# A change to a kernel

A Trainium2 kernel in raw Bass. Each change is traced through the code before it is run; then its result is given, and at the end why.

## The inputs

From the reference program:

~~~python
D_MODEL = 1024
BATCH = 1
SEQ = 1024
DEPTH = 1
CHUNK = 64
Q_BLOCK = 128
D_MIX = D_MODEL
LRU_WIDTH = D_MIX // 2
LRU_BLOCKS = 8
LRU_BLOCK_W = LRU_WIDTH // LRU_BLOCKS
CONV_W = 4
LRU_C = 8.0
ATT_WIDTH = D_MIX - LRU_WIDTH
N_HEADS = 4
HEAD_DIM = ATT_WIDTH // (2 * N_HEADS)
V_DIM = 2 * HEAD_DIM
IN_COLS = 2 * LRU_WIDTH + 3 * ATT_WIDTH
N_GROUPS = 4
EXPERTS_PER_GROUP = 4
N_EXPERTS = N_GROUPS * EXPERTS_PER_GROUP
TOP_K_IN_GROUP = 2
D_EXPERT = D_MODEL // 2
EPS = 1e-6
NEG_BIG = -1e30
kernel_name = "hybrid_rglru_diffattn_hiermoe"
_drawn_inputs = setup_inputs
def setup_inputs(seed: int = 0) -> dict:
    key = jax.random.key(seed)
    ks = jax.random.split(key, 32)
    f32 = jnp.float32
    L = DEPTH
    def nrm(k, shape, std):
        return std * jax.random.normal(k, shape, f32)
    u = jax.random.uniform(ks[9], (L, LRU_WIDTH), f32, 0.9, 0.999)
    sig = u ** (1.0 / LRU_C)
    lru_lambda = jnp.log(sig) - jnp.log1p(-sig)
    return {
        'x': nrm(ks[0], (BATCH, SEQ, D_MODEL), 1.0),
        'norm1_g': 1.0 + nrm(ks[1], (L, D_MODEL), 0.02),
        'w_in': nrm(ks[2], (L, D_MODEL, IN_COLS), D_MODEL ** -0.5),
        'conv_w': nrm(ks[3], (L, CONV_W, LRU_WIDTH), CONV_W ** -0.5),
        'conv_b': nrm(ks[4], (L, LRU_WIDTH), 0.01),
        'w_gate_a': nrm(ks[5], (L, LRU_BLOCKS, LRU_BLOCK_W, LRU_BLOCK_W), LRU_BLOCK_W ** -0.5),
        'b_gate_a': nrm(ks[6], (L, LRU_WIDTH), 0.01),
        'w_gate_x': nrm(ks[7], (L, LRU_BLOCKS, LRU_BLOCK_W, LRU_BLOCK_W), LRU_BLOCK_W ** -0.5),
        'b_gate_x': nrm(ks[8], (L, LRU_WIDTH), 0.01),
        'lru_lambda': lru_lambda,
        'lru_out_g': 1.0 + nrm(ks[10], (L, LRU_WIDTH), 0.02),
        'q_norm_g': 1.0 + nrm(ks[11], (L, HEAD_DIM), 0.02),
        'k_norm_g': 1.0 + nrm(ks[12], (L, HEAD_DIM), 0.02),
        'lambda_q1': nrm(ks[13], (L, HEAD_DIM), 0.1),
        'lambda_k1': nrm(ks[14], (L, HEAD_DIM), 0.1),
        'lambda_q2': nrm(ks[15], (L, HEAD_DIM), 0.1),
        'lambda_k2': nrm(ks[16], (L, HEAD_DIM), 0.1),
        'sub_norm_g': 1.0 + nrm(ks[17], (L, V_DIM), 0.02),
        'w_out': nrm(ks[18], (L, D_MIX, D_MODEL), D_MIX ** -0.5),
        'norm2_g': 1.0 + nrm(ks[19], (L, D_MODEL), 0.02),
        'w_router_group': nrm(ks[20], (L, D_MODEL, N_GROUPS), D_MODEL ** -0.5),
        'b_router_group': nrm(ks[21], (L, N_GROUPS), 0.01),
        'w_router_expert': nrm(ks[22], (L, N_GROUPS, D_MODEL, EXPERTS_PER_GROUP), D_MODEL ** -0.5),
        'b_router_expert': nrm(ks[23], (L, N_GROUPS, EXPERTS_PER_GROUP), 0.01),
        'w_expert_gate': nrm(ks[24], (L, N_EXPERTS, D_MODEL, D_EXPERT), D_MODEL ** -0.5),
        'w_expert_up': nrm(ks[25], (L, N_EXPERTS, D_MODEL, D_EXPERT), D_MODEL ** -0.5),
        'w_expert_down': nrm(ks[26], (L, N_EXPERTS, D_EXPERT, D_MODEL), D_EXPERT ** -0.5),
    }
def setup_inputs(seed=0):
    import zlib
    import numpy as np
    out = dict(_drawn_inputs(seed))
    spreads = {}
    factors = {'b_gate_a': 8.0,
     'b_gate_x': 8.0,
     'q_norm_g': 3.499,
     'k_norm_g': 3.623,
     'sub_norm_g': 3.729,
     'norm2_g': 2.805,
     'b_router_group': 23.797,
     'b_router_expert': 8.0}
    for name, (base, spread) in spreads.items():
        noise = np.random.default_rng([zlib.crc32(name.encode()), seed]).standard_normal(out[name].shape)
        drawn = base * np.exp(spread * noise) if base else spread * noise
        out[name] = __import__('jax').numpy.asarray(drawn.astype(out[name].dtype))
    for name, factor in factors.items():
        out[name] = (out[name] * factor).astype(out[name].dtype)
    return out
~~~

## The kernel

This version passes the check below. Parts that the changes do not touch are left out, as marked.

~~~python
import math
from contextlib import ExitStack
import concourse.bass as bass
from concourse import mybir
F32 = mybir.dt.float32
U32 = mybir.dt.uint32
I32 = mybir.dt.int32
ALU = mybir.AluOpType
ACT = mybir.ActivationFunctionType
AX = mybir.AxisListType
P = 128
EPS = 1e-6
NEG_BIG = -1e30
LAMBDA_INIT = 0.8 - 0.6 * math.exp(-0.3 * 0)
LRU_C = 8.0
CHUNK = 64
def build_block(nc, x, norm1_g, w_in, conv_w, conv_b, w_gate_a, b_gate_a, w_gate_x, b_gate_x,
                lru_lambda, lru_out_g, q_norm_g, k_norm_g, lambda_q1, lambda_k1, lambda_q2, lambda_k2,
                sub_norm_g, w_out, norm2_g, w_router_group, b_router_group, w_router_expert,
                b_router_expert, w_expert_gate, w_expert_up, w_expert_down, out, hn2_dram):
    T, D = x.shape[1], x.shape[2]
    NB = T // P
    KD = D // P
    NG, EPG = b_router_expert.shape[1], b_router_expert.shape[2]
    NE = NG * EPG
    DE = w_expert_gate.shape[3]
    KE = DE // P
    HALF = 512
    NM = 4
    HD = q_norm_g.shape[1]
    NR = NG + NG * EPG
    MAX_TILES = NE + (2 * T - NE) // P
    LIST = MAX_TILES + 1
    RING = 8
    assert D == 1024 and T == 1024 and NM * P == 512 and DE == HALF and LIST <= 32
    BASE = 16512
    used = {}
    def at(name, word, shape, dt=F32):
        n = 1
        for s in shape[1:]:
            n *= s
        used[name] = (word, word + n)
        assert BASE + 4 * (word + n) <= nc.sbuf_usable_end, name
        return nc.alloc_sbuf_tensor_at(name, shape, dt, offset=BASE + 4 * word)
    A0 = 0
    A1 = A0 + 2 * KD * T
    A2 = A1 + 4112 + 8192
    A3 = A2 + 5 * 4096
# ... lines 49 to 51 left out
    XW = 3 + T
# ... lines 53 to 78 left out
    h = at("h", A0, [P, 2, D])
    hn2 = at("hn2", A0 + 2048, [P, 2, D])
    hn2T = at("hn2T", A0 + 4096, [P, 2, KD, P])
    rc = [A0 + 12800]
    def route(name, shape, dt=F32):
        n = 1
        for s in shape[1:]:
            n *= s
        t = at(name, rc[0], shape, dt)
        rc[0] += (n + 7) // 8 * 8
        assert rc[0] <= A1
        return t
    upper = route("upper", [P, P])
    iota_row = route("iota_row", [P, P])
# ... lines 93 to 104 left out
    tincl = route("tincl", [P, NE + 1])
    slotm, stmp2 = route("slotm", [P, NB, NE]), route("stmp2", [P, NB, NE])
    slot, srow, scol = (route(f"slot{j}", [P, 2, NB]) for j in range(3))
    slot_i, srow_i, scol_i = (route(f"sloti{j}", [P, 2, NB], I32) for j in range(3))
    lrow = route("lrow", [P, 2, P])
    lval = route("lval", [P, 2, 2, 32])
    tcmp = route("tcmp", [P, 32, NE])
    texp = route("texp", [P, 32])
    lemp = route("lemp", [P, 32])
    wg = at("wg", A1, [P, KD, DE])
    wu = at("wu", A1 + 4096, [P, KD, DE])
    wd = at("wd", A1 + 8192, [P, KE, D])
    xg = at("xg", A0 + 8192, [P, D])
    xT = at("xT", A0 + 9216, [P, KD, P])
    sil = at("sil", A0 + 10240, [P, DE])
    hid = at("hid", A0 + 10752, [P, DE])
    hT = at("hT", A0 + 11264, [P, KE, P])
    ysb = at("ysb", A0 + 11776, [P, D])
    c = [A4]
    def const(name, shape, dt=F32):
        n = 1
        for s in shape[1:]:
            n *= s
        t = at(name, c[0], shape, dt)
        c[0] += (n + 7) // 8 * 8
        return t
# ... lines 131 to 135 left out
    NV = 39
    vc = const("vc", [P, 40])
    CW, CB, BA, BX, LAM, LG, QG, KG, SG = 0, 16, 20, 24, 28, 32, 36, 37, 38
# ... lines 139 to 155 left out
    ltok = const("ltok", [P, 32])
    lgate = const("lgate", [P, 32])
    tiles_i = const("tiles_i", [P, NE + 1], I32)
    texp_i = const("texp_i", [P, 32], I32)
    idx_g = const("idx_g", [P, 2], U32)
    idx_s = const("idx_s", [P, 2], U32)
    gcol = const("gcol", [P, 2])
    ps = nc.alloc_psum_tensor("ps", [P, 8, HALF], F32)
    xT_ps = ps[:, 2:4, :].rearrange("p a n -> p (a n)")
    y_ps = ps[:, 4:6, :].rearrange("p a n -> p (a n)")
    with ExitStack() as ctx:
        def sem(name):
            return ctx.enter_context(nc.semaphore(name))
# ... lines 169 to 224 left out
        op_done = sem("op_done")
        h_ready = sem("h_ready")
# ... lines 227 to 231 left out
        pad_stored = sem("pad_stored")
# ... lines 233 to 241 left out
        list_operands = sem("list_operands")
        list_mm = sem("list_mm")
        lists_ready = sem("lists_ready")
        we_landed = [sem(f"we_landed{i}") for i in range(6)]
        gather_index = sem("gather_index")
        gathered = sem("gathered")
        scatter_index = sem("scatter_index")
        scattered = sem("scattered")
        gate_done = sem("gate_done")
        up_done = sem("up_done")
        sil_ready = sem("sil_ready")
        hid_ready = sem("hid_ready")
        mxt_done = sem("mxt_done")
        mxt_evac = sem("mxt_evac")
        ht_done = sem("ht_done")
        ht_evac = sem("ht_evac")
        y_done = sem("y_done")
        gcol_ready = sem("gcol_ready")
        y_ready = sem("y_ready")
        NI = NM * NB
# ... lines 262 to 268 left out
        tpos = {s: n for n, s in enumerate(tslots)}
        def unit_columns(u):
            order = [0, 1, 2, 3, 4]
            return (order[u // NM] * NM + u % NM) * P
        def weights_of(e):
            kh, fh = KD // 2, KE // 2
            for w, t in ((w_expert_gate, wg), (w_expert_up, wu)):
                for s in range(2):
                    yield t[:, s * kh:(s + 1) * kh, :], \
                        w[0, e, s * kh * P:(s + 1) * kh * P, :].rearrange("(k p) n -> p k n", p=P)
            for s in range(2):
                yield wd[:, s * fh:(s + 1) * fh, :], \
                    w_expert_down[0, e, s * fh * P:(s + 1) * fh * P, :].rearrange("(k p) n -> p k n", p=P)
        def weights_of_dynamic(e):
            kh, fh = KD // 2, KE // 2
            for w, t in ((w_expert_gate, wg), (w_expert_up, wu)):
                for s in range(2):
                    yield t[:, s * kh:(s + 1) * kh, :], \
                        w[0, bass.ds(e, 1), s * kh * P:(s + 1) * kh * P, :].rearrange(
                            "o (k p) n -> p (o k) n", p=P)
            for s in range(2):
                yield wd[:, s * fh:(s + 1) * fh, :], \
                    w_expert_down[0, bass.ds(e, 1), s * fh * P:(s + 1) * fh * P, :].rearrange(
                        "o (k p) n -> p (o k) n", p=P)
        block = ctx.enter_context(nc.Block())
        @block.sync
        def _(sp_):
            def load_unit(u):
                if u >= RING:
                    sp_.wait_ge(group_done, 2 * (u - RING) + 2)
                sp_.dma_start(ring[:, u % RING, :, :],
                              w_in[0, :, unit_columns(u):unit_columns(u) + P]
                              .rearrange("(k p) n -> p k n", p=P)).then_inc(w_landed[u % RING], 16)
            for b in range(NB):
                if b >= 2:
                    sp_.wait_ge(hn_transposed, b - 1)
                sp_.dma_start(xs[:, b % 2, :], x[0, b * P:(b + 1) * P, :]).then_inc(x_landed[b % 2], 16)
                if b >= 2:
                    load_unit(b - 2)
            for u in range(NB - 2, 5 * NM):
                load_unit(u)
            sp_.wait_ge(lru_ready, NM)
            sp_.wait_ge(y_norm_mm, 2)
            sp_.dma_start(wout[:, :, :], w_out[0].rearrange("(k p) n -> p k n", p=P)).then_inc(wout_landed, 16)
            sp_.dma_start(wr[:, :, 0:NG], w_router_group[0].rearrange("(k p) n -> p k n", p=P)).then_inc(wout_landed, 16)
            for gq in range(NG):
                sp_.dma_start(wr[:, :, NG + gq * EPG:NG + (gq + 1) * EPG],
                              w_router_expert[0, gq].rearrange("(k p) n -> p k n", p=P)).then_inc(wout_landed, 16)
            sp_.dma_start(g2b[:, :], norm2_g.to_broadcast([P, D])).then_inc(wout_landed, 16)
            for b in range(2):
                sp_.dma_start(xr[:, b, :], x[0, b * P:(b + 1) * P, :]).then_inc(xr_landed[b], 16)
            sp_.wait_ge(pv_done, NI)
            for n, (dst, src) in enumerate(weights_of(0)):
                sp_.dma_start(dst, src).then_inc(we_landed[n], 16)
            sp_.wait_ge(pad_ready, 1)
            sp_.dma_start(hn2_dram[T:T + P, :], ysb[:, :]).then_inc(pad_stored, 16)
            for b in range(NB):
                sp_.wait_ge(h_ready, b + 1)
                sp_.dma_start(out[b * P:(b + 1) * P, :], h[:, b % 2, :]).then_inc(h_stored[b % 2], 16)
                if b + 2 < NB:
                    sp_.dma_start(xr[:, b % 2, :], x[0, (b + 2) * P:(b + 3) * P, :]).then_inc(xr_landed[b % 2], 16)
                sp_.wait_ge(hn2_ready, b + 1)
                sp_.dma_start(hn2_dram[b * P:(b + 1) * P, :], hn2[:, b % 2, :]).then_inc(hn2_stored[b % 2], 16)
            sp_.wait_ge(lists_ready, 1)
            with sp_.Fori(1, NE) as e:
                tiles_before = sp_.value_load(tiles_i[0:1, bass.ds(e - 1, 1)], min_val=1, max_val=MAX_TILES)
                for n, (dst, src) in enumerate(weights_of_dynamic(e)):
                    sp_.wait_ge((gate_done, up_done, y_done)[n // 2], tiles_before)
                    sp_.dma_start(dst, src).then_inc(we_landed[n], 16)
            for n in range(6):
                sp_.wait_ge(we_landed[n], 16 * NE)
        @block.gpsimd
        def _(pool):
            n = [0]
            def step(ins):
                n[0] += 1
                ins.then_inc(pool_seq, 1)
                pool.wait_ge(pool_seq, n[0])
            step(nc.gpsimd.memset(ident[:], 0.0))
            step(nc.gpsimd.memset(eps[:], EPS))
# ... lines 349 to 354 left out
            step(nc.gpsimd.memset(phalf[:], -0.5))
            nc.gpsimd.memset(bd[:], 0.0).then_inc(consts_built, 1)
            pool.wait_ge(group_done, 5 * NB)
            step(nc.gpsimd.iota(ndt[:], pattern=[[-1, T]], base=T - P, channel_multiplier=1,
                                allow_small_or_imprecise_dtypes=True))
            step(nc.gpsimd.tensor_scalar(nd[:], ndt[:], -1.0, None, ALU.mult))
            nc.gpsimd.memset(qz[:], 0.0).then_inc(nd_ready, 1)
            pool.wait_ge(nd_ready, 1)
            for hh in range(NM):
                if hh >= 2:
# ... lines 365 to 378 left out
            pool.wait_ge(pad_ready, 1)
            pool.dma_start(out[T:T + P, :], ysb[:, :]).then_inc(scattered, 16)
            pool.wait_ge(t_done, len(tslots))
            step(nc.gpsimd.memset(upper[:], 1.0))
            step(nc.gpsimd.affine_select(out=upper[:], in_=upper[:], compare_op=ALU.is_gt, fill=0.0,
# ... lines 384 to 390 left out
            for b in range(2):
                pool.wait_ge(hn2_stored[b], 16 * NB // 2)
                pool.wait_ge(h_stored[b], 16 * NB // 2)
            pool.wait_ge(pad_stored, 16)
            pool.wait_ge(scattered, 16)
            pool.wait_ge(lists_ready, 1)
            nt = pool.value_load(tiles_i[0:1, NE:NE + 1], min_val=NE, max_val=MAX_TILES)
            def gather():
                nc.gpsimd.indirect_dma_start(
                    out=xg[:], out_offset=None, in_=hn2_dram,
                    in_offset=bass.IndirectOffsetOnAxis(ap=idx_g[:, 0:1], axis=0)).then_inc(gathered, 16)
            step(nc.gpsimd.tensor_copy(idx_g[:, 0:1], ltok[:, 0:1]))
            gather()
            with pool.Fori(0, nt) as g:
                pool.wait_ge(mxt_done, g + 1)
                nc.gpsimd.tensor_copy(idx_g[:, 0:1], ltok[:, bass.ds(g + 1, 1)]).then_inc(gather_index, 1)
                pool.wait_ge(lists_ready, 1)
                pool.wait_ge(gather_index, g + 1)
                gather()
                pool.wait_ge(scattered, g * 16 + 16)
                nc.gpsimd.tensor_copy(idx_s[:, 0:1], ltok[:, bass.ds(g, 1)]).then_inc(scatter_index, 1)
                pool.wait_ge(lists_ready, 1)
                pool.wait_ge(scatter_index, g + 1)
                pool.wait_ge(y_ready, g + 1)
                nc.gpsimd.indirect_dma_start(
                    out=out, out_offset=bass.IndirectOffsetOnAxis(ap=idx_s[:, 0:1], axis=0),
                    in_=ysb[:], in_offset=None, compute_op=ALU.add).then_inc(scattered, 16)
            pool.wait_ge(scattered, nt * 16 + 16)
            pool.wait_ge(gathered, nt * 16 + 16)
        @block.scalar
        def _(act):
            n = [0]
            def step(ins):
                n[0] += 1
                ins.then_inc(act_seq, 1)
                act.wait_ge(act_seq, n[0])
            A = nc.scalar.activation
# ... lines 428 to 432 left out
            for src, row, cnt in vrows:
                act.dma_start(vrow[row:row + cnt, :], src).then_inc(vec_landed, 16)
                nvec += 16
            for src, row in ((q_norm_g, QG), (k_norm_g, KG)):
                for s in range(2):
                    act.dma_start(vrow[row:row + 1, s * HD:(s + 1) * HD], src).then_inc(vec_landed, 16)
                    nvec += 16
            for j, src in enumerate((lambda_q1, lambda_k1, lambda_q2, lambda_k2)):
                act.dma_start(lamv[:, j, :], src.to_broadcast([P, HD])).then_inc(bcast_landed, 16)
            act.dma_start(g1b[:, :], norm1_g.to_broadcast([P, D])).then_inc(g1_landed, 16)
            act.wait_ge(consts_built, 1)
            for gi, src in enumerate((w_gate_a, w_gate_x)):
# ... lines 445 to 514 left out
            for t in range(NI + 3):
# ... lines 516 to 522 left out
                for kind, tt in ((kd, tt) for kd, tt in tslots
# ... lines 524 to 528 left out
                    if kind == "w":
                        w = P * (tt % NB + 1)
                        if tt >= 2:
                            act.wait_ge(pv_done, tt - 1)
                        A(wT[:, tt % 2, 0:w], src[:, 0:w], ACT.Copy).then_inc(t_evac, 1)
                    else:
                        A(yatt[:, tt, :], src, ACT.Copy, scale=lams[:, 6:7]).then_inc(t_evac, 1)
            for b in range(NB + 1):
                if b < NB:
                    act.wait_ge(h_ready, b + 1)
                    step(A(junk[:], h[:, b % 2, :], ACT.Square, accum_out=ss[:, b:b + 1]))
                    A(ss[:, b:b + 1], ss[:, b:b + 1], ACT.Sqrt, scale=1.0 / D, bias=eps[:, 0:1]).then_inc(h_rms, 1)
                if b >= 1:
                    bb = b - 1
                    act.wait_ge(xt2_done, bb + 1)
                    if bb >= 2:
                        act.wait_ge(r_done, bb - 1)
                    A(hn2T[:, bb % 2, :, :], ps[:, 4:6, :].rearrange("p a (k n) -> p (a k) n", n=P), ACT.Copy).then_inc(xt2_evac, 1)
            act.wait_ge(route_max, 1)
            step(A(gexp[:], gexp[:], ACT.Exp))
            A(edif[:], edif[:], ACT.Exp).then_inc(route_exp, 1)
            act.wait_ge(lists_ready, 1)
            nt = act.value_load(tiles_i[0:1, NE:NE + 1], min_val=NE, max_val=MAX_TILES)
            act.wait_ge(mxt_done, 1)
            A(xT[:, :, :].rearrange("p k n -> p (k n)"), xT_ps, ACT.Copy).then_inc(mxt_evac, 1)
            with act.Fori(0, nt) as g:
                act.wait_ge(gate_done, g + 1)
                A(sil[:], ps[:, 0, :], ACT.Silu).then_inc(sil_ready, 1)
                act.wait_ge(mxt_done, g + 2)
                A(xT[:, :, :].rearrange("p k n -> p (k n)"), xT_ps, ACT.Copy).then_inc(mxt_evac, 1)
                act.wait_ge(ht_done, g + 1)
                A(hT[:, :, :].rearrange("p k n -> p (k n)"), ps[:, 6, :], ACT.Copy).then_inc(ht_evac, 1)
        @block.vector
        def _(dve):
            n = [0]
            V = nc.vector
            def step(ins):
                n[0] += 1
                ins.then_inc(dve_seq, 1)
                dve.wait_ge(dve_seq, n[0])
# ... lines 569 to 571 left out
            for hh in range(NM):
                step(V.tensor_scalar(qgh[:, hh:hh + 1], vc[:, QG:QG + 1], HD ** -0.5 / slope[hh], None, ALU.mult))
            V.tensor_scalar(lams[:, 6:7], vc[:, SG:SG + 1], 1.0 - LAMBDA_INIT, None, ALU.mult).then_inc(vec_ready, 1)
            dve.wait_ge(vec_ready, 1)
            dve.wait_ge(bcast_landed, 64)
# ... lines 577 to 714 left out
            def first_max(onehot, values, top, free, cnt):
                step(V.tensor_reduce(out=top, in_=values, axis=AX.X, op=ALU.max))
                step(V.tensor_tensor(onehot, values, top.unsqueeze(2).to_broadcast([P, NB, cnt]), ALU.is_equal))
                step(V.tensor_scalar(free, onehot[:, :, 0], -1.0, 1.0, ALU.mult, ALU.add))
                for j in range(1, cnt):
                    step(V.tensor_tensor(onehot[:, :, j], onehot[:, :, j], free, ALU.mult))
                    if j < cnt - 1:
                        step(V.tensor_tensor(free, free, onehot[:, :, j], ALU.subtract))
# ... lines 723 to 779 left out
                                     ALU.is_equal, ALU.mult))
                V.tensor_scalar(lval[:, jj, 1, :], iota_row[:, 0:32], scol[:, jj, b:b + 1], gates[:, jj, b:b + 1],
                                ALU.is_equal, ALU.mult).then_inc(list_operands, 1)
            step(V.tensor_tensor(tcmp[:], iota_row[:, 0:32].unsqueeze(2).to_broadcast([P, 32, NE]),
                                 tincl[:, 0:NE].unsqueeze(1).to_broadcast([P, 32, NE]), ALU.is_ge))
            step(V.tensor_reduce(out=texp[:], in_=tcmp[:], axis=AX.X, op=ALU.add))
            step(V.tensor_copy(texp_i[:], texp[:]))
            dve.wait_ge(list_mm, 2 * NB)
            step(V.tensor_copy(ltok[:], ps[:, 2, 0:32]))
            step(V.tensor_copy(lgate[:], ps[:, 2, 32:64]))
            step(V.tensor_scalar(lemp[:], ltok[:], 0.0, 1.0, ALU.is_equal, ALU.mult))
            step(V.scalar_tensor_tensor(out=ltok[:], in0=ltok[:], scalar=-1.0, in1=lemp[:], op0=ALU.add, op1=ALU.add))
            step(V.tensor_tensor(lemp[:], lemp[:], pad1[:], ALU.mult))
            V.tensor_tensor(ltok[:], ltok[:], lemp[:], ALU.add).then_inc(lists_ready, 1)
            dve.wait_ge(lists_ready, 1)
            nt = dve.value_load(tiles_i[0:1, NE:NE + 1], min_val=NE, max_val=MAX_TILES)
            dve.wait_ge(pad_stored, 16)
            dve.wait_ge(scattered, 16)
            with dve.Fori(0, nt) as g:
                V.tensor_copy(gcol[:, 0:1], lgate[:, bass.ds(g, 1)]).then_inc(gcol_ready, 1)
                dve.wait_ge(sil_ready, g + 1)
                dve.wait_ge(up_done, g + 1)
                V.tensor_tensor(hid[:], ps[:, 1, :], sil[:], ALU.mult).then_inc(hid_ready, 1)
                dve.wait_ge(gcol_ready, g + 1)
                dve.wait_ge(y_done, g + 1)
                dve.wait_ge(scattered, g * 16 + 16)
                V.tensor_scalar(ysb[:], y_ps, gcol[:, 0:1], None, ALU.mult).then_inc(y_ready, 1)
                dve.wait_ge(y_ready, g + 1)
        @block.tensor
        def _(pe):
            mm_, tr = nc.tensor.matmul, nc.tensor.transpose
# ... lines 811 to 813 left out
            for b in range(NB):
# ... lines 815 to 818 left out
                for kk in range(KD):
                    last = tr(ps[:, 2 * (b % 2) + kk // 4, kk % 4 * P:(kk % 4 + 1) * P],
                              xs[:, b % 2, kk * P:(kk + 1) * P], ident[:])
                last.then_inc(hn_transposed, 1)
            pe.wait_ge(hnT_act, NB)
            pe.wait_ge(hnT_dve, NB)
            def bank_free(g):
                if g < 4 * NM:
                    pe.wait_ge(lru_evac, g + 1)
                elif g < 8 * NM:
                    pe.wait_ge(qk_done, g - 4 * NM + 1)
                else:
                    pe.wait_ge(v_evac, g - 8 * NM + 1)
            def qk_norm(j):
                pe.wait_ge(qk_sq, j + 1)
                if j >= 2:
                    pe.wait_ge(qk_rms, j - 1)
                mm_(ps[:, 4 + j % 2, :], ones_blk[:], sq[:, j % 2, :], start=True, stop=True).then_inc(qk_mm, 1)
# ... lines 837 to 923 left out
            for b in range(NB + 2):
# ... lines 925 to 942 left out
                if 1 <= b <= NB:
# ... lines 944 to 947 left out
                    for kk in range(KD):
                        last = tr(ps[:, 4 + kk // 4, kk % 4 * P:(kk % 4 + 1) * P], hn2[:, bb % 2, kk * P:(kk + 1) * P], ident[:])
                    last.then_inc(xt2_done, 1)
            pe.wait_ge(mask_ready, 1)
            pe.wait_ge(h_ready, NB)
            mm_(ps[:, 0, 0:NB * NE], upper[:], msum[:].rearrange("p b e -> p (b e)"), start=True, stop=False)
            mm_(ps[:, 0, 0:NB * NE], ones[:], mcum[:].rearrange("p b e -> p (b e)"), start=False, stop=True).then_inc(prefix_done, 1)
            mm_(ps[:, 1, 0:NE], ones[:], mtot[:], start=True, stop=True).then_inc(prefix_done, 1)
            for j in range(2 * NB):
                jj = j % 2
                pe.wait_ge(list_operands, j + 1)
                mm_(ps[:, 2, 0:64], lrow[:, jj, :], lval[:, jj, :, :].rearrange("p a n -> p (a n)"),
                    start=(j == 0), stop=(j == 2 * NB - 1)).then_inc(list_mm, 1)
            pe.wait_ge(lists_ready, 1)
            nt = pe.value_load(tiles_i[0:1, NE:NE + 1], min_val=NE, max_val=MAX_TILES)
            def rows_transposed():
                for kk in range(KD):
                    last = tr(ps[:, 2 + kk // 4, kk % 4 * P:(kk % 4 + 1) * P], xg[:, kk * P:(kk + 1) * P], ident[:])
                last.then_inc(mxt_done, 1)
            pe.wait_ge(gathered, 16)
            rows_transposed()
            with pe.Fori(0, nt) as g:
                landed = pe.value_load(texp_i[0:1, bass.ds(g, 1)], min_val=0, max_val=NE - 1) * 16 + 16
                pe.wait_ge(mxt_evac, g + 1)
                for bank, w, done, s0 in ((0, wg, gate_done, 0), (1, wu, up_done, 2)):
                    for kk in range(KD):
                        if kk % (KD // 2) == 0:
                            pe.wait_ge(we_landed[s0 + kk // (KD // 2)], landed)
                        last = mm_(ps[:, bank, :], xT[:, kk, :], w[:, kk, :], start=(kk == 0), stop=(kk == KD - 1))
                    last.then_inc(done, 1)
                pe.wait_ge(gathered, g * 16 + 32)
                rows_transposed()
                pe.wait_ge(hid_ready, g + 1)
                for f in range(KE):
                    last = tr(ps[:, 6, f * P:(f + 1) * P], hid[:, f * P:(f + 1) * P], ident[:])
                last.then_inc(ht_done, 1)
                pe.wait_ge(ht_evac, g + 1)
                for s in range(2):
                    for f in range(KE):
                        if s == 0 and f % (KE // 2) == 0:
                            pe.wait_ge(we_landed[4 + f // (KE // 2)], landed)
                        last = mm_(ps[:, 4 + s, :], hT[:, f, :], wd[:, f, s * HALF:(s + 1) * HALF],
                                   start=(f == 0), stop=(f == KE - 1))
                last.then_inc(y_done, 1)
_NAMES = ['x', 'norm1_g', 'w_in', 'conv_w', 'conv_b', 'w_gate_a', 'b_gate_a', 'w_gate_x', 'b_gate_x',
          'lru_lambda', 'lru_out_g', 'q_norm_g', 'k_norm_g', 'lambda_q1', 'lambda_k1', 'lambda_q2', 'lambda_k2',
          'sub_norm_g', 'w_out', 'norm2_g', 'w_router_group', 'b_router_group', 'w_router_expert',
          'b_router_expert', 'w_expert_gate', 'w_expert_up', 'w_expert_down']
def kernel(**inputs):
# ... lines 997 to 1002 left out
    for name in _NAMES:
        a = _np.ascontiguousarray(inputs[name])
        arrays[f"in_{name}"] = a
        args.append(nc.dram_tensor(f"in_{name}", a.shape, _mybir.dt.from_np(a.dtype), kind="ExternalInput").ap())
    _, T, D = inputs['x'].shape
    out = nc.dram_tensor("out_rows", (T + 128, D), _mybir.dt.float32, kind="ExternalOutput").ap()
    hn2 = nc.dram_tensor("hn2_rows", (T + 128, D), _mybir.dt.float32, kind="Internal").ap()
# ... lines 1010 to 1013 left out
~~~

## The check

Each version is built for the chip and then run in the instruction-level simulator with its race detector on. The run must end, and the outputs must be finite and agree with the reference within bounds. A version can fail by a data race, a semaphore race, a deadlock, NaN or inf, wrong values, a read of memory that it has not written, or a refusal by the build. The simulator fills memory that was never written with NaN and refuses most reads of bytes that still belong to an earlier tile. The race detector takes semaphore waits and drains, with what follows from them, as order. Queue order serves between TensorE's matmuls and transposes, except in the row-tile case below; on another engine it does not order a compute instruction's write after an earlier compute instruction's read, whatever the distance. It also counts as data races, when nothing orders them, two engines on one PSUM bank and 32-partition quadrant, reads included; two matmuls from different row tiles of one tiling mode into one bank and quadrant; and two Pool instructions in which different Q7 cores both read or both write the same 16 partitions, the cores being counted from each operand's start partition. A wait on an engine's compute instruction covers its earlier compute instructions. Most reads of SBUF or PSUM bytes last written under another tensor's name are refused, padding included.

## Change 1, to the kernel above

~~~diff
--- before.py
+++ after.py
@@ -3,6 +3,7 @@
 import concourse.bass as bass
 from concourse import mybir
 F32 = mybir.dt.float32
+F32R = mybir.dt.float32r
 U32 = mybir.dt.uint32
 I32 = mybir.dt.int32
 ALU = mybir.AluOpType
@@ -79,7 +80,7 @@
     h = at("h", A0, [P, 2, D])
     hn2 = at("hn2", A0 + 2048, [P, 2, D])
     hn2T = at("hn2T", A0 + 4096, [P, 2, KD, P])
-    rc = [A0 + 12800]
+    rc = [A0 + 12288]
     def route(name, shape, dt=F32):
         n = 1
         for s in shape[1:]:
@@ -108,18 +109,24 @@
     slot_i, srow_i, scol_i = (route(f"sloti{j}", [P, 2, NB], I32) for j in range(3))
     lrow = route("lrow", [P, 2, P])
     lval = route("lval", [P, 2, 2, 32])
-    tcmp = route("tcmp", [P, 32, NE])
-    texp = route("texp", [P, 32])
+    tcmp = route("tcmp", [P, 33, NE])
+    texp = route("texp", [P, 33])
+    tchg = route("tchg", [P, 33])
     lemp = route("lemp", [P, 32])
-    wg = at("wg", A1, [P, KD, DE])
-    wu = at("wu", A1 + 4096, [P, KD, DE])
-    wd = at("wd", A1 + 8192, [P, KE, D])
-    xg = at("xg", A0 + 8192, [P, D])
-    xT = at("xT", A0 + 9216, [P, KD, P])
-    sil = at("sil", A0 + 10240, [P, DE])
-    hid = at("hid", A0 + 10752, [P, DE])
-    hT = at("hT", A0 + 11264, [P, KE, P])
-    ysb = at("ysb", A0 + 11776, [P, D])
+    NC = 4
+    KC = KD // NC
+    raw = at("raw", A1, [P, 3, NC, KC * DE])
+    split_at = [A0 + 6144 + 2048 * n for n in range(3)] + [A2 + 2048 * n for n in range(3 * NC - 3)]
+    whi = [at(f"whi{n}", split_at[n], [P, KC, DE], F32R) for n in range(3 * NC)]
+    wlo = [at(f"wlo{n}", split_at[n] + 1024, [P, KC, DE], F32R) for n in range(3 * NC)]
+    xg = at("xg", A0, [P, D])
+    xTh = at("xTh", A0 + 1024, [P, KD, P], F32R)
+    xTl = at("xTl", A0 + 2048, [P, KD, P], F32R)
+    sil = at("sil", A0 + 3072, [P, DE])
+    hid = at("hid", A0 + 3584, [P, DE])
+    hTh = at("hTh", A0 + 4096, [P, KE, P], F32R)
+    hTl = at("hTl", A0 + 4608, [P, KE, P], F32R)
+    ysb = at("ysb", A3 + 1024, [P, D])
     c = [A4]
     def const(name, shape, dt=F32):
         n = 1
@@ -156,7 +163,9 @@
     ltok = const("ltok", [P, 32])
     lgate = const("lgate", [P, 32])
     tiles_i = const("tiles_i", [P, NE + 1], I32)
-    texp_i = const("texp_i", [P, 32], I32)
+    texp_i = const("texp_i", [P, 33], I32)
+    tlast_i = const("tlast_i", [P, 32], I32)
+    tfirst_i = const("tfirst_i", [P, 32], I32)
     idx_g = const("idx_g", [P, 2], U32)
     idx_s = const("idx_s", [P, 2], U32)
     gcol = const("gcol", [P, 2])
@@ -242,13 +251,16 @@
         list_operands = sem("list_operands")
         list_mm = sem("list_mm")
         lists_ready = sem("lists_ready")
-        we_landed = [sem(f"we_landed{i}") for i in range(6)]
+        we_landed = [[sem(f"we_landed{j}_{i}") for i in range(NC)] for j in range(3)]
+        hi_ready = [sem(f"hi_ready{j}") for j in range(3)]
+        lo_ready = [sem(f"lo_ready{j}") for j in range(3)]
+        part_used = [sem(f"part_used{j}") for j in range(3)]
+        hT_lo = sem("hT_lo")
+        mxT_lo = sem("mxT_lo")
         gather_index = sem("gather_index")
         gathered = sem("gathered")
         scatter_index = sem("scatter_index")
         scattered = sem("scattered")
-        gate_done = sem("gate_done")
-        up_done = sem("up_done")
         sil_ready = sem("sil_ready")
         hid_ready = sem("hid_ready")
         mxt_done = sem("mxt_done")
@@ -270,26 +282,10 @@
         def unit_columns(u):
             order = [0, 1, 2, 3, 4]
             return (order[u // NM] * NM + u % NM) * P
-        def weights_of(e):
-            kh, fh = KD // 2, KE // 2
-            for w, t in ((w_expert_gate, wg), (w_expert_up, wu)):
-                for s in range(2):
-                    yield t[:, s * kh:(s + 1) * kh, :], \
-                        w[0, e, s * kh * P:(s + 1) * kh * P, :].rearrange("(k p) n -> p k n", p=P)
-            for s in range(2):
-                yield wd[:, s * fh:(s + 1) * fh, :], \
-                    w_expert_down[0, e, s * fh * P:(s + 1) * fh * P, :].rearrange("(k p) n -> p k n", p=P)
-        def weights_of_dynamic(e):
-            kh, fh = KD // 2, KE // 2
-            for w, t in ((w_expert_gate, wg), (w_expert_up, wu)):
-                for s in range(2):
-                    yield t[:, s * kh:(s + 1) * kh, :], \
-                        w[0, bass.ds(e, 1), s * kh * P:(s + 1) * kh * P, :].rearrange(
-                            "o (k p) n -> p (o k) n", p=P)
-            for s in range(2):
-                yield wd[:, s * fh:(s + 1) * fh, :], \
-                    w_expert_down[0, bass.ds(e, 1), s * fh * P:(s + 1) * fh * P, :].rearrange(
-                        "o (k p) n -> p (o k) n", p=P)
+        W_EXPERTS = (w_expert_gate, w_expert_up, w_expert_down)
+        def part_of(j, c, e):
+            rows = (KD, KD, KE)[j] * P // NC
+            return W_EXPERTS[j][0, e, c * rows:(c + 1) * rows, :]
         block = ctx.enter_context(nc.Block())
         @block.sync
         def _(sp_):
@@ -318,8 +314,10 @@
             for b in range(2):
                 sp_.dma_start(xr[:, b, :], x[0, b * P:(b + 1) * P, :]).then_inc(xr_landed[b], 16)
             sp_.wait_ge(pv_done, NI)
-            for n, (dst, src) in enumerate(weights_of(0)):
-                sp_.dma_start(dst, src).then_inc(we_landed[n], 16)
+            for j in range(3):
+                for c in range(NC):
+                    sp_.dma_start(raw[:, j, c, :].rearrange("p (k n) -> p k n", n=(DE, DE, D)[j]),
+                                  part_of(j, c, 0).rearrange("(k p) n -> p k n", p=P)).then_inc(we_landed[j][c], 16)
             sp_.wait_ge(pad_ready, 1)
             sp_.dma_start(hn2_dram[T:T + P, :], ysb[:, :]).then_inc(pad_stored, 16)
             for b in range(NB):
@@ -329,14 +327,16 @@
                     sp_.dma_start(xr[:, b % 2, :], x[0, (b + 2) * P:(b + 3) * P, :]).then_inc(xr_landed[b % 2], 16)
                 sp_.wait_ge(hn2_ready, b + 1)
                 sp_.dma_start(hn2_dram[b * P:(b + 1) * P, :], hn2[:, b % 2, :]).then_inc(hn2_stored[b % 2], 16)
-            sp_.wait_ge(lists_ready, 1)
             with sp_.Fori(1, NE) as e:
-                tiles_before = sp_.value_load(tiles_i[0:1, bass.ds(e - 1, 1)], min_val=1, max_val=MAX_TILES)
-                for n, (dst, src) in enumerate(weights_of_dynamic(e)):
-                    sp_.wait_ge((gate_done, up_done, y_done)[n // 2], tiles_before)
-                    sp_.dma_start(dst, src).then_inc(we_landed[n], 16)
-            for n in range(6):
-                sp_.wait_ge(we_landed[n], 16 * NE)
+                for j in range(3):
+                    for c in range(NC):
+                        sp_.wait_ge(lo_ready[j], e * NC + (c + 1 - NC))
+                        sp_.dma_start(raw[:, j, c, :].rearrange("p (k n) -> p k n", n=(DE, DE, D)[j]),
+                                      part_of(j, c, bass.ds(e, 1)).rearrange("o (k p) n -> p (o k) n", p=P)
+                                      ).then_inc(we_landed[j][c], 16)
+            for j in range(3):
+                for c in range(NC):
+                    sp_.wait_ge(we_landed[j][c], 16 * NE)
         @block.gpsimd
         def _(pool):
             n = [0]
@@ -547,17 +547,52 @@
             act.wait_ge(route_max, 1)
             step(A(gexp[:], gexp[:], ACT.Exp))
             A(edif[:], edif[:], ACT.Exp).then_inc(route_exp, 1)
+            def high(j, c, e, used):
+                act.wait_ge(we_landed[j][c], e * 16 + 16)
+                if used is not None:
+                    act.wait_ge(part_used[j], used)
+                A(whi[NC * j + c][:].rearrange("p k n -> p (k n)"), raw[:, j, c, :], ACT.Copy).then_inc(hi_ready[j], 1)
+            act.wait_ge(op_done, NB)
+            act.wait_ge(h_ready, NB)
+            for j in range(3):
+                for c in range(NC):
+                    high(j, c, 0, None)
             act.wait_ge(lists_ready, 1)
             nt = act.value_load(tiles_i[0:1, NE:NE + 1], min_val=NE, max_val=MAX_TILES)
-            act.wait_ge(mxt_done, 1)
-            A(xT[:, :, :].rearrange("p k n -> p (k n)"), xT_ps, ACT.Copy).then_inc(mxt_evac, 1)
-            with act.Fori(0, nt) as g:
-                act.wait_ge(gate_done, g + 1)
+            def x_evac(count):
+                act.wait_ge(mxt_done, count)
+                A(xTh[:, :, :].rearrange("p k n -> p (k n)"), xT_ps, ACT.Copy).then_inc(mxt_evac, 1)
+            def silu(g):
+                act.wait_ge(part_used[0], g * NC + NC)
                 A(sil[:], ps[:, 0, :], ACT.Silu).then_inc(sil_ready, 1)
-                act.wait_ge(mxt_done, g + 2)
-                A(xT[:, :, :].rearrange("p k n -> p (k n)"), xT_ps, ACT.Copy).then_inc(mxt_evac, 1)
-                act.wait_ge(ht_done, g + 1)
-                A(hT[:, :, :].rearrange("p k n -> p (k n)"), ps[:, 6, :], ACT.Copy).then_inc(ht_evac, 1)
+            def h_evac(g):
+                act.wait_ge(ht_done, g)
+                A(hTh[:, :, :].rearrange("p k n -> p (k n)"), ps[:, 6, :], ACT.Copy).then_inc(ht_evac, 1)
+            x_evac(1)
+            silu(0)
+            x_evac(2)
+            with act.Fori(1, nt) as g:
+                e = act.value_load(texp_i[0:1, bass.ds(g, 1)], min_val=0, max_val=NE - 1)
+                last = act.value_load(tlast_i[0:1, bass.ds(g, 1)], min_val=0, max_val=1)
+                first = act.value_load(tfirst_i[0:1, bass.ds(g, 1)], min_val=0, max_val=1)
+                with act.If(last != 0):
+                    for c in range(NC - 1):
+                        high(0, c, e + 1, g * NC + (c + 1))
+                    silu(g)
+                    h_evac(g)
+                    high(0, NC - 1, e + 1, g * NC + NC)
+                    for c in range(NC - 1):
+                        high(1, c, e + 1, g * NC + (c + 1))
+                    x_evac(g + 2)
+                    high(1, NC - 1, e + 1, g * NC + NC)
+                with act.Else():
+                    silu(g)
+                    h_evac(g)
+                    x_evac(g + 2)
+                with act.If(first != 0):
+                    for c in range(NC):
+                        high(2, c, e, g * NC + (c + 1 - NC))
+            h_evac(nt)
         @block.vector
         def _(dve):
             n = [0]
@@ -780,10 +815,17 @@
                                      ALU.is_equal, ALU.mult))
                 V.tensor_scalar(lval[:, jj, 1, :], iota_row[:, 0:32], scol[:, jj, b:b + 1], gates[:, jj, b:b + 1],
                                 ALU.is_equal, ALU.mult).then_inc(list_operands, 1)
-            step(V.tensor_tensor(tcmp[:], iota_row[:, 0:32].unsqueeze(2).to_broadcast([P, 32, NE]),
-                                 tincl[:, 0:NE].unsqueeze(1).to_broadcast([P, 32, NE]), ALU.is_ge))
+            step(V.tensor_tensor(tcmp[:], iota_row[:, 0:33].unsqueeze(2).to_broadcast([P, 33, NE]),
+                                 tincl[:, 0:NE].unsqueeze(1).to_broadcast([P, 33, NE]), ALU.is_ge))
             step(V.tensor_reduce(out=texp[:], in_=tcmp[:], axis=AX.X, op=ALU.add))
             step(V.tensor_copy(texp_i[:], texp[:]))
+            step(V.tensor_tensor(tchg[:, 0:32], texp[:, 1:33], texp[:, 0:32], ALU.is_gt))
+            step(V.tensor_copy(tfirst_i[:, 1:32], tchg[:, 0:31]))
+            step(V.memset(tchg[:, 32:33], 0.0))
+            step(V.tensor_copy(tfirst_i[:, 0:1], tchg[:, 32:33]))
+            step(V.scalar_tensor_tensor(out=tchg[:, 0:32], in0=texp[:, 0:32], scalar=float(NE - 1), in1=tchg[:, 0:32],
+                                        op0=ALU.is_lt, op1=ALU.mult))
+            step(V.tensor_copy(tlast_i[:], tchg[:, 0:32]))
             dve.wait_ge(list_mm, 2 * NB)
             step(V.tensor_copy(ltok[:], ps[:, 2, 0:32]))
             step(V.tensor_copy(lgate[:], ps[:, 2, 32:64]))
@@ -792,19 +834,63 @@
             step(V.tensor_tensor(lemp[:], lemp[:], pad1[:], ALU.mult))
             V.tensor_tensor(ltok[:], ltok[:], lemp[:], ALU.add).then_inc(lists_ready, 1)
             dve.wait_ge(lists_ready, 1)
+            def low(j, c, count):
+                dve.wait_ge(hi_ready[j], count)
+                V.tensor_tensor(wlo[NC * j + c][:].rearrange("p k n -> p (k n)"), raw[:, j, c, :],
+                                whi[NC * j + c][:].rearrange("p k n -> p (k n)").bitcast(F32),
+                                ALU.subtract).then_inc(lo_ready[j], 1)
+            def x_low(count):
+                dve.wait_ge(mxt_evac, count)
+                V.tensor_tensor(xTl[:, :, :].rearrange("p k n -> p (k n)"), xT_ps,
+                                xTh[:, :, :].rearrange("p k n -> p (k n)").bitcast(F32), ALU.subtract).then_inc(mxT_lo, 1)
+            def h_low(g):
+                dve.wait_ge(ht_evac, g)
+                V.tensor_tensor(hTl[:, :, :].rearrange("p k n -> p (k n)"), ps[:, 6, :],
+                                hTh[:, :, :].rearrange("p k n -> p (k n)").bitcast(F32), ALU.subtract).then_inc(hT_lo, 1)
+            def hidden(g):
+                dve.wait_ge(sil_ready, g + 1)
+                dve.wait_ge(part_used[1], g * NC + NC)
+                V.tensor_tensor(hid[:], ps[:, 1, :], sil[:], ALU.mult).then_inc(hid_ready, 1)
+            def gated(g):
+                V.tensor_copy(gcol[:, 0:1], lgate[:, bass.ds(g - 1, 1)]).then_inc(gcol_ready, 1)
+                dve.wait_ge(gcol_ready, g)
+                dve.wait_ge(part_used[2], g * NC)
+                dve.wait_ge(scattered, g * 16)
+                V.tensor_scalar(ysb[:], y_ps, gcol[:, 0:1], None, ALU.mult).then_inc(y_ready, 1)
+            x_low(1)
+            for j in range(3):
+                for c in range(NC):
+                    low(j, c, c + 1)
+                if j == 0:
+                    dve.wait_ge(pad_stored, 16)
+            hidden(0)
+            x_low(2)
             nt = dve.value_load(tiles_i[0:1, NE:NE + 1], min_val=NE, max_val=MAX_TILES)
-            dve.wait_ge(pad_stored, 16)
-            dve.wait_ge(scattered, 16)
-            with dve.Fori(0, nt) as g:
-                V.tensor_copy(gcol[:, 0:1], lgate[:, bass.ds(g, 1)]).then_inc(gcol_ready, 1)
-                dve.wait_ge(sil_ready, g + 1)
-                dve.wait_ge(up_done, g + 1)
-                V.tensor_tensor(hid[:], ps[:, 1, :], sil[:], ALU.mult).then_inc(hid_ready, 1)
-                dve.wait_ge(gcol_ready, g + 1)
-                dve.wait_ge(y_done, g + 1)
-                dve.wait_ge(scattered, g * 16 + 16)
-                V.tensor_scalar(ysb[:], y_ps, gcol[:, 0:1], None, ALU.mult).then_inc(y_ready, 1)
-                dve.wait_ge(y_ready, g + 1)
+            with dve.Fori(1, nt) as g:
+                e = dve.value_load(texp_i[0:1, bass.ds(g, 1)], min_val=0, max_val=NE - 1)
+                last = dve.value_load(tlast_i[0:1, bass.ds(g, 1)], min_val=0, max_val=1)
+                first = dve.value_load(tfirst_i[0:1, bass.ds(g, 1)], min_val=0, max_val=1)
+                with dve.If(last != 0):
+                    for c in range(NC - 1):
+                        low(0, c, e * NC + (c + 1 + NC))
+                    h_low(g)
+                    low(0, NC - 1, e * NC + 2 * NC)
+                    for c in range(NC - 1):
+                        low(1, c, e * NC + (c + 1 + NC))
+                    hidden(g)
+                    x_low(g + 2)
+                    low(1, NC - 1, e * NC + 2 * NC)
+                with dve.Else():
+                    h_low(g)
+                    hidden(g)
+                    x_low(g + 2)
+                with dve.If(first != 0):
+                    for c in range(NC):
+                        low(2, c, e * NC + (c + 1))
+                gated(g)
+                dve.wait_ge(y_ready, g)
+            h_low(nt)
+            gated(nt)
         @block.tensor
         def _(pe):
             mm_, tr = nc.tensor.matmul, nc.tensor.transpose
@@ -966,29 +1052,45 @@
                 last.then_inc(mxt_done, 1)
             pe.wait_ge(gathered, 16)
             rows_transposed()
-            with pe.Fori(0, nt) as g:
-                landed = pe.value_load(texp_i[0:1, bass.ds(g, 1)], min_val=0, max_val=NE - 1) * 16 + 16
-                pe.wait_ge(mxt_evac, g + 1)
-                for bank, w, done, s0 in ((0, wg, gate_done, 0), (1, wu, up_done, 2)):
-                    for kk in range(KD):
-                        if kk % (KD // 2) == 0:
-                            pe.wait_ge(we_landed[s0 + kk // (KD // 2)], landed)
-                        last = mm_(ps[:, bank, :], xT[:, kk, :], w[:, kk, :], start=(kk == 0), stop=(kk == KD - 1))
-                    last.then_inc(done, 1)
-                pe.wait_ge(gathered, g * 16 + 32)
-                rows_transposed()
-                pe.wait_ge(hid_ready, g + 1)
+            def product(j, banks, lhs, count):
+                per = (KD, KD, KE)[j] // NC
+                for c in range(NC):
+                    pe.wait_ge(lo_ready[j], count + c)
+                    for kk in range(per):
+                        n = c * per + kk
+                        for a, w in ((0, whi), (0, wlo), (1, whi)):
+                            for s, bank in enumerate(banks):
+                                part = w[NC * j + c]
+                                rhs = part[:, kk, :] if j < 2 else part[:, s, :]
+                                last = mm_(ps[:, bank, :], lhs[a][:, n, :], rhs,
+                                           start=(n == 0 and a == 0 and w is whi),
+                                           stop=(n == (KD, KD, KE)[j] - 1 and a == 1))
+                    last.then_inc(part_used[j], 1)
+            def hidden_transposed():
                 for f in range(KE):
                     last = tr(ps[:, 6, f * P:(f + 1) * P], hid[:, f * P:(f + 1) * P], ident[:])
                 last.then_inc(ht_done, 1)
-                pe.wait_ge(ht_evac, g + 1)
-                for s in range(2):
-                    for f in range(KE):
-                        if s == 0 and f % (KE // 2) == 0:
-                            pe.wait_ge(we_landed[4 + f // (KE // 2)], landed)
-                        last = mm_(ps[:, 4 + s, :], hT[:, f, :], wd[:, f, s * HALF:(s + 1) * HALF],
-                                   start=(f == 0), stop=(f == KE - 1))
-                last.then_inc(y_done, 1)
+            pe.wait_ge(mxT_lo, 1)
+            product(0, (0,), (xTh, xTl), 1)
+            product(1, (1,), (xTh, xTl), 1)
+            pe.wait_ge(gathered, 32)
+            rows_transposed()
+            with pe.Fori(1, nt) as g:
+                e = pe.value_load(texp_i[0:1, bass.ds(g, 1)], min_val=0, max_val=NE - 1)
+                e_before = pe.value_load(texp_i[0:1, bass.ds(g - 1, 1)], min_val=0, max_val=NE - 1)
+                pe.wait_ge(mxT_lo, g + 1)
+                pe.wait_ge(hid_ready, g)
+                product(0, (0,), (xTh, xTl), e * NC + 1)
+                hidden_transposed()
+                product(1, (1,), (xTh, xTl), e * NC + 1)
+                pe.wait_ge(gathered, g * 16 + 32)
+                rows_transposed()
+                pe.wait_ge(hT_lo, g)
+                product(2, (4, 5), (hTh, hTl), e_before * NC + 1)
+            pe.wait_ge(hid_ready, nt)
+            hidden_transposed()
+            pe.wait_ge(hT_lo, nt)
+            product(2, (4, 5), (hTh, hTl), NE * NC - NC + 1)
 _NAMES = ['x', 'norm1_g', 'w_in', 'conv_w', 'conv_b', 'w_gate_a', 'b_gate_a', 'w_gate_x', 'b_gate_x',
           'lru_lambda', 'lru_out_g', 'q_norm_g', 'k_norm_g', 'lambda_q1', 'lambda_k1', 'lambda_q2', 'lambda_k2',
           'sub_norm_g', 'w_out', 'norm2_g', 'w_router_group', 'b_router_group', 'w_router_expert',
~~~

### Trace

1. The hunks, in order.
 - Adds `F32R`.
 - `route` starts at A0+12288. `tcmp` and `texp` grow to 33 and `tchg` is new. `wg/wu/wd` become `raw` at A1, plus 12 `whi` and 12 `wlo`. `xg`, `xTh`, `xTl`, `sil`, `hid`, `hTh`, `hTl` move to A0..A0+5120, and `ysb` to A3+1024.
 - Constants: `texp_i` 33 wide, `tlast_i`, `tfirst_i`.
 - Semaphores: a 3x4 `we_landed`, then `hi_ready`, `lo_ready`, `part_used`, `hT_lo`, `mxT_lo`. `gate_done` and `up_done` go.
 - SP: weight loads in 12 parts, refills paced by `lo_ready`.
 - ACT: `high` copies, `x_evac`, `silu`, `h_evac`, loop from 1 with `If`.
 - DVE: first/last flags, `low` residuals, loop from 1, `gated(g)` one tile late.
 - PE: three-term products, down product one tile late, loop from 1.
 - The gpsimd block has no hunk.

2. Space. `whi0..2/wlo0..2` take A0+6144 to A0+12288, which meets `route` exactly. Route growth is 16+8+40 = 64 words against 512 gained. `raw` is 3*4*1024 = 12288 words in A1..A2 (12304). Nine split pairs take A2..A2+18432, below A3 = A2+20480. No overlap among these. `ysb` at A3+1024 lies over tensors whose lines (49 to 78) are left out; the pad writer is left out as well, so that placement stays undecided.

3. Could the first `high` writes land on live data? ACT has passed `route_max`, and then waits `op_done` NB and `h_ready` NB; the output projection and the reads of `xr` are therefore over. The routing maxima need all router products. The waits cover what is printed. `low` on DVE waits `hi_ready[j]`, after the same point.

4. Could `xg` at A0 meet `h`? Pool waits `h_stored` and `hn2_stored` for both slots, then `lists_ready`, before `gather()`. The ACT square of `h` precedes `h_rms`, hence `hn2`. `xTl` over `hn2` is written after `mxt_evac`, which follows PE's new transposes, and PE's older transposes complete earlier. Ordered.

5. SP refill: for e=1 the wait is `lo_ready[j] >= 4 + (c+1-4)` = c+1, the residual of expert 0's part c, and `low` itself follows `high`. For e=15, c=3 it is 60, the count after expert 14. Both readers of `raw` are covered. Each part has its own semaphore, so two DMAs in flight do not share a count.

6. Operand legality: matmul operands are F32R tiles written as F32R by ACT and DVE; DVE reads `whi` through a bitcast. `x_low` has one PSUM input (`xT_ps`) and one SBUF input, within the Trainium skill's PSUM limit of one PSUM tensor input for VectorE. `product` with banks (4, 5) starts only at n=0, a=0, `whi`, once per bank. No fault printed here.

7. Prologue. PE: `gathered >= 16`, transposes, `mxt_done`=1. ACT `x_evac(1)`, DVE `x_low(1)`, `mxT_lo`=1. DVE then makes the residuals, `lo_ready[j]`=4. PE runs gate and up for tile 0, bringing `part_used[0]` and `[1]` to 4. It then waits `gathered >= 32`.

8. Who supplies gather 2? Pool issued gather 1 before its loop. Pool trip 0 waits `mxt_done >= 1`, copies the index and calls `gather()`: `gathered` reaches 32. PE transposes, `mxt_done`=2. ACT does `silu(0)` and `x_evac(2)`; DVE does `hidden(0)` and `x_low(2)`. All three enter their loops at g=1.

9. Pool meanwhile continues trip 0: `scattered >= 16` holds from the pad DMA, `idx_s` is written, then `pool.wait_ge(y_ready, g + 1)` is a wait for 1. Gather 3 belongs to trip 1, later in the same Pool stream, so it cannot be issued before `y_ready` reaches 1.

10. Who raises `y_ready` to 1? Only `gated(1)`, near the end of DVE trip 1. It waits `part_used[2] >= 4`. These four increments come from PE's `product(2, (4, 5), ...)` in PE trip 1.

11. PE trip 1 in order: `mxT_lo >= 2`, `hid_ready >= 1`, gate product, `hidden_transposed()`, up product, then `pe.wait_ge(gathered, g * 16 + 32)` = 48, `rows_transposed()`, `hT_lo >= 1`, and only then product 2. The wait for 48 needs three completed gathers. Cycle: PE waits for gather 3; gather 3 sits behind Pool's wait for `y_ready` 1; `y_ready` 1 needs `part_used[2]` from PE behind the wait.

12. Is there another source for 48? `gathered` is incremented only in `gather()`; the calls printed are one before the loop and one per Pool trip. The before version used `gathered >= g*16+32` at PE trip 0 (32), and made y for tile g in the same trip g, so Pool trip 0 could finish. The shift makes PE want gather g+2 before the y of tile g-1. The DVE side closes too: `x_low(3)` stands before `gated(1)` and needs `mxt_done` 3, also behind gather 3. No data can avoid it, since `nt >= NE` = 16 makes trip 1 always run.

13. A second hang depends on data: gate and up weights of expert e+1 are made only where `tlast_i[g]` is set with g >= 1. If expert 0 has one tile, `tlast_i[0]` is never looked at, and PE trip 1 waits `lo_ready[0] >= 5` while it stays at 4. Whether the routing gives expert 0 more than 128 rows is not decided by printed lines.

14. Weighing. The cycle of step 11 holds on every schedule, in the second tile of the expert loop. Step 13 would also be a hang. The unseen placement of `ysb` could give a race or a stale read sooner, but nothing printed supports it. The forecast is a deadlock: PE at `gathered >= 48`, Pool at `y_ready >= 1`, DVE and ACT behind them.

Verdict before the run: it deadlocks (chance of passing: 3 in 100).

### Result

The version deadlocked.

~~~text
DeadlockException: Deadlock detected!
simulate(): machine quiescent with 24 timeline(s) still parked — deadlock:
  core 0 I-1184: parked on SemWait { wait: SyncWait { sync_type: semaphore, id: 216, ant_name: Some("mxt_done"), wait_mode: sem_ge_reg, wait_value: None, wait_reg: Some("Activation_tmp_1181") }, receive_overhead_ns: 8 }
  core 0 I-2552: parked on SemWait { wait: SyncWait { sync_type: semaphore, id: 217, ant_name: Some("mxt_evac"), wait_mode: sem_ge_reg, wait_value: None, wait_reg: Some("DVE_tmp_2549") }, receive_overhead_ns: 7 }
  core 0 I-342: parked on SemWait { wait: SyncWait { sync_type: semaphore, id: 203, ant_name: Some("lo_ready1"), wait_mode: sem_ge_reg, wait_value: None, wait_reg: Some("SP_tmp_303") }, receive_overhead_ns: 0 }
  core 0 I-4378: parked on SemWait { wait: SyncWait { sync_type: semaphore, id: 211, ant_name: Some("gathered"), wait_mode: sem_ge_reg, wait_value: None, wait_reg: Some("PE_tmp_4375") }, receive_overhead_ns: 29 }
[cut]
~~~

## Trying a fix

Step 11 found it. PE's `gathered` line is the wait for 48. ACT's `mxt_done` and DVE's `mxt_evac` wait for 3. The message is cut before any Pool line. Repair: Pool must issue gather g+2 before scattering tile g-1, as `gated(g)` now produces it one trip late.

~~~diff
--- before.py
+++ after.py
@@ -402,18 +402,24 @@
             step(nc.gpsimd.tensor_copy(idx_g[:, 0:1], ltok[:, 0:1]))
             gather()
-            with pool.Fori(0, nt) as g:
+            pool.wait_ge(mxt_done, 1)
+            step(nc.gpsimd.tensor_copy(idx_g[:, 0:1], ltok[:, 1:2]))
+            gather()
+            def scatter(g):
+                pool.wait_ge(scattered, g * 16)
+                nc.gpsimd.tensor_copy(idx_s[:, 0:1], ltok[:, bass.ds(g - 1, 1)]).then_inc(scatter_index, 1)
+                pool.wait_ge(lists_ready, 1)
+                pool.wait_ge(scatter_index, g)
+                pool.wait_ge(y_ready, g)
+                nc.gpsimd.indirect_dma_start(
+                    out=out, out_offset=bass.IndirectOffsetOnAxis(ap=idx_s[:, 0:1], axis=0),
+                    in_=ysb[:], in_offset=None, compute_op=ALU.add).then_inc(scattered, 16)
+            with pool.Fori(1, nt) as g:
                 pool.wait_ge(mxt_done, g + 1)
                 nc.gpsimd.tensor_copy(idx_g[:, 0:1], ltok[:, bass.ds(g + 1, 1)]).then_inc(gather_index, 1)
                 pool.wait_ge(lists_ready, 1)
-                pool.wait_ge(gather_index, g + 1)
+                pool.wait_ge(gather_index, g)
                 gather()
-                pool.wait_ge(scattered, g * 16 + 16)
-                nc.gpsimd.tensor_copy(idx_s[:, 0:1], ltok[:, bass.ds(g, 1)]).then_inc(scatter_index, 1)
-                pool.wait_ge(lists_ready, 1)
-                pool.wait_ge(scatter_index, g + 1)
-                pool.wait_ge(y_ready, g + 1)
-                nc.gpsimd.indirect_dma_start(
-                    out=out, out_offset=bass.IndirectOffsetOnAxis(ap=idx_s[:, 0:1], axis=0),
-                    in_=ysb[:], in_offset=None, compute_op=ALU.add).then_inc(scattered, 16)
+                scatter(g)
+            scatter(nt)
             pool.wait_ge(scattered, nt * 16 + 16)
             pool.wait_ge(gathered, nt * 16 + 16)
~~~

Pool trip g issues gather g+2 before waiting for `y_ready` g, so the cycle opens. Totals stay nt+1 gathers and nt scatters plus the pad store. SP stopped at `lo_ready1`, past all `lo_ready0` waits for expert 2, so tile 1 ends expert 0 and step 13's hang should not occur on this data. The risk is a hidden fault in later trips, such as a race, a count or the float32r sums; passing is still likelier. Chance of passing: 82 in 100.

The patched version passed the check.

The run confirms that the cycle is gone and that the check passes on this input; the patched version was not run on a chip. The patch cures the fault and keeps the change whole: only Pool's order moves, and each scatter still waits for its own `y_ready`. Still to mend is the hang of step 13: an expert 0 with one tile leaves `tlast_i[0]` unread, and no run had such an input.

## Why change 1 failed

The deciding rule comes from the code: each engine's stream stops at its wait, so where that wait can end only after another engine has moved on, the count that the other engine awaits must be reachable from what stands before it. Before the change PE made the y of tile g in trip g, after needing only gather g+2, which Pool issued ahead of its `y_ready` wait in that trip. A chip would hang too (not run), since the Trainium skill's "Debugging Trainium Hangs" names unsatisfiable semaphore waits as a cause.

The trace in hindsight. Step 11, with steps 8 to 10 and 12, decided it. Steps 3 and 4 lean on left-out lines for the routing maxima and the order behind `hn2`; step 2 left `ysb` undecided. The hang of step 13 was not met, since on this input expert 0 has a second tile. The pass shows no race from `ysb` on this input.

To carry over. When a stage is software-pipelined by one trip on some engines, take the first shifted trip and count, for each wait, the increments that every other engine can give before it meets a wait that itself depends on this one, including engines the diff leaves alone.
